# A change to a kernel

A Trainium2 kernel in Tile. Each change is traced through the code before it is run; then its result is given, and at the end why.

## The inputs

From the reference program:

~~~python
D_MODEL = 2048
BATCH = 1
SEQ = 512
DEPTH = 2
CHUNK = 64
N_META = 16
D_A = D_MODEL // 2
CONV_WIDTH = 31
H_B = 8
DH_B = D_MODEL // (2 * H_B)
D_C = D_MODEL // 8
H_IDX = 16
D_IDX = 64
TOPK_MAX = 256
Q_BLOCK = 128
N_BUCKETS = 32
MAX_DISTANCE = 128
D_MIX_EVEN = D_A + H_B * DH_B
EVEN_SPLITS = (D_A, D_A, D_A, H_B * DH_B, D_C, H_B * DH_B, H_IDX * D_IDX, D_IDX, H_IDX)
P_EVEN = sum(EVEN_SPLITS)
H_C = 16
DK_C = D_MODEL // H_C
DV_C = D_MODEL // H_C
D_REC = H_C * DK_C
N_EVEN = (DEPTH + 1) // 2
N_ODD = DEPTH // 2
RMS_EPS = 1e-6
LN_EPS = 1e-5
NEG_INF = -1e30
kernel_name = 'chunk_causal_hybrid_conv_dsa_hgrn2'
_drawn_inputs = setup_inputs
def setup_inputs(seed: int = 0) -> dict:
    key = jax.random.key(seed)
    ks = jax.random.split(key, 20)
    nrm = lambda k, shape, s: jax.random.normal(k, shape, jnp.float32) * s
    return {
        'x': nrm(ks[0], (BATCH, SEQ, D_MODEL), 1.0),
        'meta_tokens': nrm(ks[1], (N_META, D_MODEL), 1.0),
        'norm_gain': 1.0 + nrm(ks[2], (DEPTH, D_MODEL), 0.02),
        'final_norm_gain': 1.0 + nrm(ks[3], (D_MODEL,), 0.02),
        'rel_bias_table': nrm(ks[4], (N_BUCKETS, H_B), 0.5),
        'w_in_even': nrm(ks[5], (N_EVEN, D_MODEL, P_EVEN), D_MODEL ** -0.5),
        'conv_w': nrm(ks[6], (N_EVEN, CONV_WIDTH, D_A), CONV_WIDTH ** -0.5),
        'conv_b': nrm(ks[7], (N_EVEN, D_A), 0.01),
        'conv_ln_gain': 1.0 + nrm(ks[8], (N_EVEN, D_A), 0.02),
        'conv_ln_bias': nrm(ks[9], (N_EVEN, D_A), 0.01),
        'kv_norm_gain': 1.0 + nrm(ks[10], (N_EVEN, D_C), 0.02),
        'w_uk': nrm(ks[11], (N_EVEN, H_B, D_C, DH_B), D_C ** -0.5),
        'w_uv': nrm(ks[12], (N_EVEN, H_B, D_C, DH_B), D_C ** -0.5),
        'w_out_even': nrm(ks[13], (N_EVEN, D_MIX_EVEN, D_MODEL), D_MIX_EVEN ** -0.5),
        'w_in_odd': nrm(ks[14], (N_ODD, D_MODEL, 4 * D_REC), D_MODEL ** -0.5),
        'lb_logits': nrm(ks[15], (DEPTH, D_REC), 0.1),
        'rec_norm_gain': 1.0 + nrm(ks[16], (N_ODD, D_REC), 0.02),
        'w_out_odd': nrm(ks[17], (N_ODD, D_REC, D_MODEL), D_REC ** -0.5),
    }
def setup_inputs(seed=0):
    import zlib
    import numpy as np
    out = dict(_drawn_inputs(seed))
    spreads = {}
    factors = {'norm_gain': 2.893,
     'final_norm_gain': 8.64,
     'conv_b': 8.0,
     'conv_ln_gain': 31.73,
     'conv_ln_bias': 58.231,
     'kv_norm_gain': 8.0,
     'lb_logits': 8.0,
     'rec_norm_gain': 25.773}
    for name, (base, spread) in spreads.items():
        noise = np.random.default_rng([zlib.crc32(name.encode()), seed]).standard_normal(out[name].shape)
        drawn = base * np.exp(spread * noise) if base else spread * noise
        out[name] = __import__('jax').numpy.asarray(drawn.astype(out[name].dtype))
    for name, factor in factors.items():
        out[name] = (out[name] * factor).astype(out[name].dtype)
    return out
~~~

## The kernel

This version passes the check below. Parts that the changes do not touch are left out, as marked.

~~~python
import math
from contextlib import ExitStack
import numpy as np
import concourse.bass as bass
import concourse.tile as tile
from concourse import mybir
from concourse._compat import with_exitstack
F32 = mybir.dt.float32
F32R = mybir.dt.float32r
F16 = mybir.dt.float16
U8 = mybir.dt.uint8
AF = mybir.ActivationFunctionType
OP = mybir.AluOpType
AX = mybir.AxisListType.X
SEQ = 512
NM = 16
T = SEQ + NM
HT = T // 2
D = 2048
KT = D // 128
# ... lines 21 to 48 left out
V_RG = V_LL1 + 16
NV = V_RG + 16
S_KW, S_QI, S_C, S_GLU, S_GQ, S_GA = 0, 3, 1, 11, 27, 43
S_OE = 51
S_FQV = 67
S_G = S_FQV + 48
S_OO = S_G + 16
# ... lines 56 to 58 left out
def trunk_kernel(ctx: ExitStack, tc: tile.TileContext, x: bass.AP, w: bass.AP, wukv: bass.AP,
# ... lines 60 to 62 left out
    V, S, G, P, Q = nc.vector, nc.scalar, nc.gpsimd, nc.tensor, nc.sync
    def band(level):
        return tc.high_priority(level * 1000000)
    WGT, EVAC, SIDE, CONV = 5, 4, 3, 2
    consts = ctx.enter_context(tc.tile_pool(name="consts", bufs=1, side="left"))
    wpool = ctx.enter_context(tc.tile_pool(name="wpool", bufs=3, side="left"))
    main_ps = ctx.enter_context(tc.tile_pool(name="main_ps", bufs=3, space=bass.MemoryType.PSUM))
    side_ps = ctx.enter_context(tc.tile_pool(name="side_ps", bufs=3, space=bass.MemoryType.PSUM))
    dram = ctx.enter_context(tc.tile_pool(name="dram", bufs=1, space=bass.MemoryType.DRAM))
# ... lines 72 to 102 left out
    V.memset(c15, 1.5)
    eps_c = cst([128, 1], F32, "eps_c")
    V.memset(eps_c, EPS * 256 / D)
    eps_l = cst([128, 1], F32, "eps_l")
    V.memset(eps_l, LN_EPS)
    warm = main_ps.tile([128, 512], F32, name="mps", bufs=3)
    for _ in range(10):
        P.matmul(warm[:, :128], ones_d, ones_d, start=True, stop=True)
    bandc.__exit__(None, None, None)
    def col(c):
        return vec[:, c:c + 1]
    with band(CONV):
# ... lines 115 to 123 stand in the diff
        used, uh, ul = [t.rearrange("p (k m) -> p k m", m=128)[:, :, :m] for t in (w32, hi, lo)]
        halved[:] = [S.activation(uh, used, AF.Copy),
                     V.tensor_tensor(ul, used, uh.bitcast(F32), op=OP.subtract)]
        return hi, lo
    def stripe(s, X, wide=True, order=(0, 1), got=None, ring=None, m=128):
        cols = (slice(0, HT), slice(HT, T)) if wide else (slice(NM, T),)
        ring = [r or mps for r in ring or (None, None)]
        parts = [(r(), sl) for r, sl in zip(ring, cols)]
        parts = [(p[:, :sl.stop - sl.start], sl) for p, sl in parts]
        for n, half in enumerate(order):
            stripe_half(s, X, parts, n, half, got, m)
        return parts
    def mps():
        return main_ps.tile([128, 512], F32, name="mps", bufs=3)
    def stripe_half(s, X, parts, n, half, got=None, m=128):
        with band(WGT):
            hi, lo = got[s, half] if got and (s, half) in got else load_half(w[s, half])
        for o, sl in parts:
            products(o[:m], hi, lo, [[x[:, sl] for x in X[half * 8 + k]] for k in range(8)], n == 0, n == 1, m)
    def products(o, hi, lo, X, start, stop, m=128):
        issued = []
        for k, (xh, xl) in enumerate(X):
            ws = slice(k * 128, k * 128 + m)
            P.matmul(o, hi[:, ws], xh, start=start and k == 0, stop=False)
            P.matmul(o, hi[:, ws], xl, start=False, stop=False)
            issued.append(P.matmul(o, lo[:, ws], xh, start=False, stop=stop and k == len(X) - 1))
        return issued
    def evac(dst, parts, rstd):
        o = T - dst.shape[-1]
        for p, sl in parts:
            V.tensor_tensor(dst[:, sl.start - o:sl.stop - o], p[:dst.shape[0]], rstd[:dst.shape[0], sl],
                            op=OP.mult)
    def split2(hi, lo, src, scale=1.0):
        if scale == 1.0:
            S.activation(hi, src, AF.Copy)
            V.tensor_tensor(lo, src, hi.bitcast(F32), op=OP.subtract)
        else:
            S.activation(hi, src, AF.Copy, scale=scale)
            V.scalar_tensor_tensor(lo, src, scale, hi.bitcast(F32), op0=OP.mult, op1=OP.subtract)
    def split(pool, src, scale, gname="xh", lname="xl", n=T, bufs=KT):
        xh = pool.tile([128, T], F32R, name=gname, bufs=bufs)
        xl = pool.tile([128, T], F32R, name=lname, bufs=bufs)
        S.activation(xh[:, T - n:], src, AF.Identity, scale=scale)
        V.scalar_tensor_tensor(xl[:, T - n:], src, scale, xh[:, T - n:].bitcast(F32),
                               op0=OP.mult, op1=OP.subtract)
        return xh, xl
    def mean_bcast(ones, src, tmp, n=T, ring=(None, None)):
        pieces = []
        step = HT if n == T else n
        for o in range(0, n, step):
            p = (ring[len(pieces)] or ps1)()
            for j, s in enumerate(src):
                P.matmul(p[:, :step], ones, s[:, o:o + step], start=j == 0, stop=j == len(src) - 1)
            pieces.append((p[:, :step], slice(o, o + step)))
        return pieces
    def rstd_from(pieces, dst, eps, tmp=None, scale=1.0, eps_s=None):
        for p, sl in pieces:
            S.activation(dst[:, sl], p, AF.Ln, bias=eps, scale=scale)
            S.activation(dst[:, sl], dst[:, sl], AF.Exp, scale=-0.5)
            if tmp is not None:
                t = tmp[:, sl]
                S.activation(t, dst[:, sl], AF.Square)
                V.scalar_tensor_tensor(t, p, eps_s, t, op0=OP.add, op1=OP.mult)
                S.activation(t, t, AF.Identity, scale=-0.5 * scale, bias=c15)
                V.tensor_tensor(dst[:, sl], dst[:, sl], t, op=OP.mult)
    FORM = {1: "B11", 2: "B21", 3: "B22", 4: "T4", 5: "N1", 6: "N2", 7: "T3"}
    wsum = {}
    def sum_step(what, m, pair):
        a = {11: w[pair[0], 0], 12: w[pair[0], 1], 21: w[pair[1], 0], 22: w[pair[1], 1]}
        if what == "copy":
            dst = wsum[pair, m] = dram.tile([128, 1024], F32, name=f"ws{pair[0]}_{m}")
            src = {7: a[11], 5: a[21], 6: wsum.get((pair, 5)), 3: wsum.get((pair, 6))}[m]
            return (Q if m in (5, 7) and pair in EPAIRS else G).dma_start(dst, src)
        src = {7: a[21], 5: a[22], 6: a[11], 3: a[12]}[m]
        return G.dma_start(wsum[pair, m], src, accum_op=OP.add, max_dma_last_dim=4096)
    def product_weights(pair, m):
        return {1: w[pair[0], 0], 2: w[pair[0], 1], 4: w[pair[1], 1]}[m] if m in (1, 2, 4) else wsum[pair, m]
    EPAIRS = [(S_OE + i, S_OE + 8 + i) for i in range(8)]
    OPAIRS = [(S_OO + 2 * i, S_OO + 2 * i + 1) for i in range(8)]
    plain_steps = [("copy", m, pr) for pr in EPAIRS for m in (7, 5)]
    steps = [(what, m, pr) for g in (0, 4)
             for what, m in (("add", 7), ("add", 5), ("copy", 6), ("add", 6), ("copy", 3), ("add", 3))
# ... lines 206 to 222 stand in the diff
    def some_steps(todo, n, behind):
        with tc.issue_after(behind.ins):
            for _ in range(min(n, len(todo))):
                sum_step(*todo.pop(0))
    def paced_steps(todo, n, src, pool):
        if not todo:
            return
        with band(SIDE):
            p = pool.tile([128, 1], F32, name="pace", bufs=1)
# ... lines 232 to 242 stand in the diff
    def et(shape, dt, name, bufs):
        return epools[EROLE.get(name, "es")].tile(shape, dt, name=name, bufs=bufs)
    for role in ("em", "ec", "es", "ek", "ei"):
        eopen[role] = tc.tile_pool(name=role, bufs=2, side="right")
        epools[role] = eopen[role].__enter__()
    E = epools["ek"]
    spares = [0]
    def spare():
        spares[0] += 1
        return epools["ei"].tile([128, T], F32R, name=("kih", "kil")[spares[0] % 2], bufs=1).bitcast(F32)
    X0 = []
    first = {}
    xin = []
    last = {}
    def in_turn(queue, make):
        with ExitStack() as turn:
            if queue in last:
                turn.enter_context(tc.issue_after(last[queue].ins))
            last[queue] = make()
    def split_tile(k):
        place = ("z", 8) if k < 8 else STAGE[k - 8]
        hin = et([128, T], F32, *place) if place else spare()
        Q.dma_start(hin, x[k])
        xh = r1p.tile([128, T], F32R, name="xh", bufs=KT)
        xl = r1p.tile([128, T], F32R, name="xl", bufs=KT)
        g = col(V_G0 + k)
        in_turn("a", lambda: S.activation(xh, hin, AF.Identity, scale=g))
        in_turn("v", lambda: V.scalar_tensor_tensor(xl, hin, g, xh.bitcast(F32), op0=OP.mult, op1=OP.subtract))
        X0.append((xh, xl))
        xin.append(hin)
    def split_weights(s, half, part=None):
        m = KWM if s == S_KW else 128
        if part in (None, 0):
            w32 = wpool.tile([128, 1024], F32, name="w32", bufs=4)
            if s == S_KW:
                hi, lo = [et([128, 5, 128], F32, *(("Vt", 3), ("pt", 2))[half]).rearrange("p a b -> p (a b)")
                          .bitcast(F32R) for _ in range(2)]
            else:
                hi, lo = [wpool.tile([128, 1040], F32R, name=n, bufs=3)[:, :1024] for n in ("wh", "wl")]
            first[s, half] = hi, lo
            raw[s, half] = w32
        hi, lo = first[s, half]
        w32 = raw[s, half]
# ... lines 286 to 309 left out
    for k in range(KT):
        xh, xl = X0[k]
# ... lines 312 to 320 left out
    with band(EVAC):
        for k in range(KT):
# ... lines 323 to 327 left out
            else:
                sq = et([128, T], F32, "sq", 3)
# ... lines 330 to 334 left out
    ps = kwp
# ... lines 336 to 340 left out
    for j in range(2):
        ps = c0p if j == 0 else stripe(S_C + 1, X0, got=first, ring=(ps1, ps1))
# ... lines 343 to 345 left out
        with band(SIDE):
            sq = et([128, T], F32, "sq", 3)
# ... lines 348 to 390 left out
    def load_keys_values(pr):
        with band(WGT):
            kvw.append(E.tile([128, 1024], F32, name="kvw", bufs=1))
            Q.dma_start(kvw[0], wukv[pr])
    def keys_values(pr):
# ... lines 396 to 399 left out
        for hh in range(2):
            Kh = et([128, T], F32, "Kh", 3)
            for half in range(2):
                sl = slice(half * HT, half * HT + HT)
# ... lines 404 to 435 left out
    def scores(j):
        ps = stripe(S_QI + j, X0, wide=False)
# ... lines 438 to 441 left out
        lo, up = slice(0, 64), slice(64, 128)
# ... lines 443 to 474 left out
    def glu(i):
        ps = stripe(S_GLU + 2 * i, X0)
# ... lines 477 to 481 left out
        ps = stripe(S_GLU + 2 * i + 1, X0)
# ... lines 483 to 496 left out
    def gate(s, dst, X, rstd, wide=True):
        ps = stripe(s, X, wide=wide)
# ... lines 499 to 523 left out
        S.activation(L, L, AF.Exp, bias=st[:, 0:1], scale=-1.0, accum_out=st[:, 2:3])
        V.reciprocal(st[:, 3:4], st[:, 2:3])
        S.activation(L, L, AF.Identity, scale=st[:, 3:4])
# ... lines 527 to 543 left out
    def attend(h, qh, gb, Kh, Vt):
        o = pso()
        both = E.tile([128, 2 * T], F32R, name=("uh", "ul")[h % 2], bufs=1)
# ... lines 547 to 601 left out
    def head(h):
# ... lines 603 to 611 left out
        ps = stripe(S_GQ + 2 * h + 1, X0)
# ... lines 613 to 626 left out
    def layer_norm():
        with band(CONV):
# ... lines 629 to 636 left out
            for i in range(8):
# ... lines 638 to 640 left out
                else:
                    sq = et([128, T], F32, "sq", 3)
# ... lines 643 to 647 left out
    for step in EVEN:
        what, i = step[0], int(step[1:])
# ... lines 650 to 656 left out
    for i in range(8):
# ... lines 658 to 661 left out
        with band(SIDE):
# ... lines 663 to 665 left out
            th = et([128, T], F32, "gt", 3)
# ... lines 667 to 674 left out
    keep = ctx.enter_context(tc.tile_pool(name="keep", bufs=1, side="left", reuse_waits="tile"))
# ... lines 676 to 680 left out
        hi, lo = [xfp.tile([128, HT], F32R, name=n, bufs=24) for n in ("fh", "fl")]
# ... lines 682 to 696 left out
                hl = [r1p.tile([128, T], F32R, name=n, bufs=KT) for n in ("xh", "xl")]
# ... lines 698 to 707 left out
    rstd1 = keep.tile([128, T], F32, name="rstd1", bufs=1)
    halves_of = [et([128, T], F32, "acc", 2), et([128, T], F32, "acc", 2)]
    X1 = [None] * KT
    squared = [0]
    def residual(n):
# ... lines 713 to 715 left out
        G.dma_start(C[n], x[n])
    def finish1(n):
        X1[n] = split(r1p, C[n], col(V_G1 + n))
        G.dma_start(h1d[n], C[n])
        squared[0] += 1
        if squared[0] == 1:
            S.activation(rstd1, C[n], AF.Square)
            return None
        sq = et([128, T], F32, "sq", 3)
        act = S.activation(sq, C[n], AF.Square)
        V.tensor_tensor(rstd1, rstd1, sq, op=OP.add)
        return act
    with band(EVAC):
# ... lines 729 to 731 left out
        for n in range(8, KT):
            residual(n)
    us = [halves_of[p // 2][:, p % 2 * HT:(p % 2 + 1) * HT] for p in range(8)]
    turns = [(p, m) for m in (2, 3, 1, 6, 5, 7, 4) for p in range(8)]
    for at, (pr, m) in enumerate(turns):
        u, c0, c1 = us[pr], C[pr], C[8 + pr]
        o = (mps if at % 7 < 3 else ps1)()[:, :HT]
        with band(WGT):
            hi, lo = strassen_weights(EPAIRS[pr], m)
        products(o, hi, lo, forms0[FORM[m]], True, True)
        with band(EVAC):
            if m == 2:
                V.tensor_tensor(c0[:, LT], c0[:, LT], o, op=OP.add)
            elif m == 3:
# ... lines 746 to 757 stand in the diff
                V.tensor_tensor(c0[:, RT], c0[:, RT], o, op=OP.add)
                V.tensor_tensor(c1[:, RT], c1[:, RT], o, op=OP.subtract)
                finish1(pr)
            elif m == 7:
                V.tensor_tensor(u, u, o, op=OP.add)
                both = c1.rearrange("p (c t) -> p c t", c=2)
                V.tensor_tensor(both, both, u[:, None, :].to_broadcast([128, 2, HT]), op=OP.subtract)
            else:
                V.tensor_tensor(c1[:, LT], c1[:, LT], o, op=OP.subtract)
                last = finish1(8 + pr)
    with band(EVAC):
        with tc.issue_after(last.ins):
            S.preload_act_table_set("natural_log_exp_and_others")
        rstd_from(mean_bcast(ones_d, [rstd1], None), rstd1, eps_r)
# ... lines 772 to 775 left out
    HS = SEQ // 2
    def on_tile(k, wide=False):
        t = hp.tile([128, T if k in (12, 14) else SEQ], F32, name=f"on{k}", bufs=1)
        return t if wide else t[:, :SEQ]
    gp = tc.tile_pool(name="gp", bufs=2, side="left", reuse_waits="tile")
    gpp = gp.__enter__()
    halfs = slice(NM, NM + HS), slice(NM + HS, T)
    gforms = {name: [] for name in FORM.values()}
    for k in range(8):
        for name, j, c in (("B11", k, 0), ("B21", 8 + k, 0), ("B22", 8 + k, 1)):
            gforms[name].append([t[:, halfs[c]] for t in X1[j]])
    def gate_form(name, src, scale):
        hi, lo = [gpp.tile([128, HS], F32R, name=n, bufs=32) for n in ("gh", "gl")]
        S.activation(hi, src, AF.Identity, scale=scale)
        V.scalar_tensor_tensor(lo, src, scale, hi.bitcast(F32), op0=OP.mult, op1=OP.subtract)
        gforms[name].append((hi, lo))
    def gate_forms(i):
        at = (0, 2, 4)[i % 3]
        top, low = on_tile(at), on_tile(at + 1)
        for t, k in ((top, i), (low, 8 + i)):
            Q.dma_start(t, h1d[k, :, NM:])
        (a, b), (aj, bj) = [[t[:, c * HS:(c + 1) * HS] for c in range(2)] for t in (top, low)]
        g, gj = col(V_G1 + i), col(V_G1 + 8 + i)
        n1 = gpp.tile([128, HS], F32, name="n1", bufs=1)
        V.tensor_tensor(n1, a, b, op=OP.subtract)
        gate_form("N1", n1, g)
        S.activation(b, b, AF.Identity, scale=g)
        V.scalar_tensor_tensor(b, bj, gj, b, op0=OP.mult, op1=OP.subtract)
        V.scalar_tensor_tensor(a, a, g, b, op0=OP.mult, op1=OP.add)
        V.scalar_tensor_tensor(aj, aj, gj, a, op0=OP.mult, op1=OP.subtract)
        gate_form("N2", a, -1.0)
        gate_form("T3", b, 1.0)
        gate_form("T4", aj, -1.0)
    with band(SIDE):
        for i in range(8):
            gate_forms(i)
    QT = {h: on_tile(k) for h, k in zip(QHEADS, (13, 8, 9, 10, 11, 15, 6, 7))}
    def projections(h, fz, q, v):
        for j, (dst, wide) in enumerate(((fz, True), (q, False), (v, True))):
            if j == 1 and h in QT:
                continue
            ps = stripe(S_FQV + 3 * h + j, X1, wide=wide)
            with band(EVAC):
                evac(dst, ps, rstd1)
    head0 = on_tile(12, True), QT[0], on_tile(14, True)
    projections(0, *head0)
    def scaled(t):
        return V.tensor_tensor(t, t, rstd1[:, NM:], op=OP.mult)
    def q_made(h):
        with band(EVAC):
            scaled(QT[h])
            if h in QDRAM:
                Q.dma_start(qd[QDRAM.index(h)], QT[h])
    def silu_gate(t):
        with band(SIDE):
            th = gpp.tile([128, SEQ], F32, name="th", bufs=1)
            scaled(t)
# ... lines 833 to 842 stand in the diff
        act = None
        begun = set()
        for m, pr in turns:
            o = (mps if made[0] % 7 < 3 else ps1)()[:, :HS]
            with band(WGT):
# ... lines 848 to 854 stand in the diff
            done = {m2 for m2, p2 in begun if p2 == pr}
            begun.add((m, pr))
            with band(EVAC):
                if m == 1:
                    S.activation(u, o, AF.Copy)
                elif m == 2:
                    V.tensor_tensor(a, u, o, op=OP.add)
                elif m in (3, 5):
                    if done & {3, 5}:
                        V.tensor_tensor(b, b, o, op=OP.add)
                    else:
                        S.activation(b, o, AF.Copy)
                    if m == 5:
                        S.activation(bj, o, AF.Copy, scale=-1.0)
                elif m == 6:
                    V.tensor_tensor(u, u, o, op=OP.add)
                    V.tensor_tensor(b, b, u, op=OP.add)
                elif m == 7:
                    V.tensor_tensor(u, u, o, op=OP.add)
                    V.tensor_tensor(bj, bj, u, op=OP.subtract)
                else:
                    V.scalar_tensor_tensor(aj, u, -1.0, o, op0=OP.mult, op1=OP.subtract)
                if m != 4 and done | {m} >= {2, 3, 5, 6} and not done >= {2, 3, 5, 6}:
                    finished(2 * pr)
                elif m == 4:
                    act = finished(2 * pr + 1)
        return act
    def by_pass(passes):
        return [(m, pr) for ms in passes for pr in range(4) for m in ms]
    strassen(by_pass(((1, 2, 3), (5,), (6,), (7,), (4,))), QPAIRS, lambda pr: [QT[h] for h in QHEADS[2 * pr:2 * pr + 2]],
             lambda n: q_made(QHEADS[n]))
    def odd(pr):
        for h in (4 * pr + 1, 4 * pr + 3):
            if h not in QT:
                QT[h] = on_tile(h % 8 // 2)
        return QT[4 * pr + 1], QT[4 * pr + 3]
    strassen([(m, pr) for pr in range(4) for m in (1, 5, 2, 6, 3, 7, 4)], CPAIRS, odd, lambda n: q_made(2 * n + 1))
# ... lines 892 to 899 stand in the diff
    hr = tc.tile_pool(name="hr", bufs=2, side="left", reuse_waits="tile")
    hrp = hr.__enter__()
    def ht(shape, dt, name, bufs=1):
        return hrp.tile(shape, dt, name=name, bufs=bufs)
    def head_inputs(h):
        fz, v = [ht([128, T], F32, name, 2) for name in ("fz", "v")]
        if h in QT and h not in QDRAM:
            return fz, QT[h], v
        q = ht([128, SEQ], F32, "q", 3)
        if h in QT:
            G.dma_start(q, qd[QDRAM.index(h)])
# ... lines 911 to 915 left out
    with band(SIDE):
        l0, l1 = vec[:, V_LL0:V_LL0 + 16], vec[:, V_LL1:V_LL1 + 16]
        lmx = hk([128, 16], F32, "lmx")
        V.tensor_tensor(lmx, l0, l1, op=OP.max)
        loglb = hk([128, 16], F32, "loglb")
        log1m = hk([128, 16], F32, "log1m")
        V.tensor_tensor(loglb, l1, lmx, op=OP.subtract)
        V.tensor_tensor(log1m, l0, lmx, op=OP.subtract)
# ... lines 924 to 927 left out
        V.tensor_tensor(le0, le0, le1, op=OP.add)
        S.activation(le0, le0, AF.Ln)
        V.tensor_tensor(loglb, loglb, le0, op=OP.subtract)
        V.tensor_tensor(log1m, log1m, le0, op=OP.subtract)
        ones_h = hk([128, 128], F32R, "ones_h")
        S.activation(ones_h, ones_d, AF.Copy, scale=D / 128)
# ... lines 934 to 938 left out
        for i in range(2):
            pair = [hk([128, 2, SEQ], F16, f"kt{i}{c}") for c in "hl"]
# ... lines 941 to 948 left out
        S.activation(hi, src, AF.Copy, scale=scale)
        V.scalar_tensor_tensor(lo, src, scale, hi, op0=OP.mult, op1=OP.subtract)
# ... lines 951 to 954 left out
    def rec_head(h, fz, q, v):
# ... lines 956 to 958 left out
        S.activation(a, a, AF.Exp, scale=-1.0)
        S.activation(a, a, AF.Ln, bias=1.0)
        b = ht([128, T], F32, "tb", 2)
        V.scalar_tensor_tensor(b, fz, 0.0, a, op0=OP.max, op1=OP.add)
        k = ht([128, T], F32, "k", 2)
        S.activation(k, b, AF.Exp, scale=-1.0, bias=log1m[:, hc])
        V.scalar_tensor_tensor(a, fz, 0.0, a, op0=OP.min, op1=OP.subtract)
# ... lines 966 to 968 left out
        sg = ht([128, SEQ], F32, "sg", 1)
        V.tensor_scalar(sg, q, -40.0, None, op0=OP.max)
        S.activation(sg, sg, AF.Exp, scale=-1.0)
        S.activation(sg, sg, AF.Ln, bias=1.0)
        S.activation(sg, sg, AF.Exp, scale=-1.0)
        V.tensor_tensor(q, q, sg, op=OP.mult)
# ... lines 975 to 1003 left out
        for li, m in enumerate(LEVELS):
# ... lines 1005 to 1026 left out
            if m == 1:
                parts(1, 1, True, qup)
                p = key_query()
                V.tensor_tensor(A.rearrange("p b (n a) -> p b n a", a=2),
                                p.rearrange("p (a b n) -> p b n a", a=2, b=NB),
                                msk1.rearrange("p b (n a) -> p b n a", a=2).to_broadcast([128, NB, 64, 2]),
                                op=OP.mult)
                V.tensor_tensor(q, q, fb, op=OP.mult)
            V.tensor_tensor(qup, qup, halves(e[:, eo:], 1)[0].to_broadcast([128, n, m]), op=OP.mult)
            en = ht([128, elo.shape[1]], F32, f"e{m}", 2)
            V.tensor_tensor(en[:, :, None], elo, eup, op=OP.mult)
            e, eo = en, (1 if m == 8 else NM // (2 * m) if m < 8 else 0)
# ... lines 1039 to 1042 left out
        kk = ht([128, 4, 128], F32, "kk", 2)
        S.activation(kk.rearrange("p a b -> p (a b)"), p, AF.Copy, scale=KS * QS)
# ... lines 1045 to 1050 left out
        for j in range(NB):
            sl = slice(128 * j, 128 * (j + 1))
            new = ht([128, 128], F32, "st", 3)
            if j == 0:
                V.tensor_copy(new, p[:, sl])
            else:
                V.scalar_tensor_tensor(new, st, e[:, j - 1:j], p[:, sl], op0=OP.mult, op1=OP.add)
            st = new
            P.matmul(o[:, sl], st, q[:, sl], start=True, stop=False)
            P.matmul(o[:, sl], vt[:, j + 1, :], A[:, j, :], start=False, stop=True)
        sq = ht([128, SEQ], F32, "so", 1)
        S.activation(sq, o, AF.Square)
        sh = ht([128, SEQ], F32R, "sh", 1)
        S.activation(sh, sq, AF.Copy)
        sl = ht([128, SEQ], F32R, "sl", 1)
        V.tensor_tensor(sl, sq, sh.bitcast(F32), op=OP.subtract)
        rs = ht([128, SEQ], F32, "rs", 1)
        p = pst()
# ... lines 1069 to 1080 stand in the diff
        if h < 2:
            inputs[1] = inputs[1] or head_inputs(1)
        else:
            inputs[h] = head_inputs(h)
# ... lines 1085 to 1159 stand in the diff
    ungained = [[], []]
    tail = []
    def add(n, c, ps, op=OP.add):
        h2 = H2[n][:, c * HS:(c + 1) * HS]
        with tc.issue_after(tail[-1].ins) if tail else ExitStack():
            ins = V.tensor_tensor(h2, h2, ps, op=op)
        if tail:
            tail.append(ins)
    def finish(n, c):
        cs = slice(c * HS, (c + 1) * HS)
        h2, a2 = H2[n][:, cs], acc2[:, cs]
        done[c] += 1
        sq = last = None
        if done[c] == 1:
            S.activation(a2, h2, AF.Square)
        else:
            sq = tmp()
            last = S.activation(sq, h2, AF.Square)
            if done[c] < KT:
                with tc.issue_after(tail[-1].ins) if tail else ExitStack():
                    ins = V.tensor_tensor(a2, a2, sq, op=OP.add)
                if tail:
                    tail.append(ins)
        if done[c] < KT - 1:
            S.activation(h2, h2, AF.Identity, scale=col(V_GF + n))
        else:
            ungained[c].append(n)
        if done[c] == KT:
            pending.append((sq, last))
    def final(c, behind=None):
        sq, last = pending.pop()
        tk = slice(c * HS, (c + 1) * HS)
        if c == 0:
            with tc.issue_after(last.ins):
                S.preload_act_table_set("natural_log_exp_and_others")
        p = pso()[:, :HS]
        with tc.issue_after(behind.ins) if behind else ExitStack():
            P.matmul(p, ones_d, acc2[:, tk], start=True, stop=False)
        P.matmul(p, ones_d, sq, start=False, stop=True)
        rs = tmp()
        S.activation(rs, p, AF.Ln, bias=eps_r)
        rsp = ps1()[:, :HS]
        S.activation(rsp, rs, AF.Exp, scale=-0.5)
        at = 0
        for g, size in enumerate((1, 1, 2, 2, 2, 2, 2, 2, 2) if c else (2,) * 8):
            if c == 0:
                o = r1p.tile([128, T], F32R, name=("xh", "xl")[g % 2], bufs=KT).bitcast(F32)
            elif g < 2:
                o = gt2()
            elif g < 4:
                o = wpool.tile([128, 1024], F32, name="w32", bufs=4)
            else:
                o = wpool.tile([128, 1040], F32R, name=("wh", "wl")[g % 2], bufs=3)[:, :1024].bitcast(F32)
            o = o[:, :size * HS].rearrange("p (n t) -> p n t", n=size)
            with tc.issue_after(tail[-1].ins) if c == 0 and g else ExitStack():
                for i in range(size):
                    if at + i in ungained[c]:
                        tail.append(V.scalar_tensor_tensor(o[:, i, :], H2[at + i][:, tk], col(V_GF + at + i), rsp,
                                                           op0=OP.mult, op1=OP.mult))
                    else:
                        tail.append(V.tensor_tensor(o[:, i, :], H2[at + i][:, tk], rsp, op=OP.mult))
            Q.dma_start(out[at:at + size, :, tk].rearrange("n p t -> p n t"), o)
# ... lines 1222 to 1269 stand in the diff
            else:
                add(n1, 0, o, OP.subtract)
                finish(n1, 0)
            if at in (len(turns) - 3, len(turns) - 1):
                next(scaled)
    with band(EVAC):
        list(final(1))
def _bucket(d):
    n = np.abs(d)
    b = np.minimum(n, 8)
    for lim in (12, 16, 23, 32, 46, 64, 91):
        b = b + (n >= lim)
    return b + 16 * (d > 0)
def _layout(inputs):
# ... lines 1284 to 1286 left out
    a["x"] = np.ascontiguousarray(h.T).reshape(KT, 128, T)
    we, wo = f["w_in_even"][0], f["w_in_odd"][0]
    e = {}
    at = 0
    for name, size in (("glu_v", 1024), ("glu_g", 1024), ("gate_a", 1024), ("q", 1024), ("c", 256),
                       ("gate_b", 1024), ("qi", 1024), ("kw", 80)):
        e[name] = we[:, at:at + size]
        at += size
# ... lines 1295 to 1297 left out
    order = [("kw", 0)] + [("c", j) for j in range(2)] + [("qi", j) for j in range(8)]
    for i in range(8):
        order += [("glu_g", i), ("glu_v", i)]
    for i in range(8):
        order += [("gate_b", i), ("q", i)]
    order += [("gate_a", i) for i in range(8)] + [("oe", i) for i in range(16)]
    for i in range(16):
        order += [("of", i), ("oq", i), ("oi", i)]
    order += [("og", i) for i in range(16)] + [("oo", i) for i in range(16)]
    assert len(order) == NS
# ... lines 1308 to 1337 left out
def kernel(**inputs):
# ... lines 1339 to 1344 left out
    for name in _ORDER:
        arrays[f"in_{name}_dram"] = lay[name]
        args.append(nc.dram_tensor(f"in_{name}_dram", lay[name].shape,
                                   mybir.dt.from_np(lay[name].dtype), kind="ExternalInput").ap())
    args.append(nc.dram_tensor("out_0_dram", (KT, 128, SEQ), F32, kind="ExternalOutput").ap())
# ... lines 1350 to 1354 left out
~~~

## The check

Each version is built for the chip and then run in the instruction-level simulator with its race detector on. The run must end, and the outputs must be finite and agree with the reference within bounds. A version can fail by a data race, a semaphore race, a deadlock, NaN or inf, wrong values, a read of memory that it has not written, or a refusal by the build. The simulator fills memory that was never written with NaN and refuses most reads of bytes that still belong to an earlier tile. Tile gives a tile its slot at its first write; tiles of one tag take their slots in the order in which the code first writes them, while other ready work may be reordered; a deadlock over slots is found when the kernel is built.

## Change 1, to the kernel above

~~~diff
--- before.py
+++ after.py
@@ -115,9 +115,13 @@
         V.tensor_scalar(vec[:, V_CW:V_CB], vec[:, V_CW:V_CB], 0.5, None, op0=OP.mult)
         V.tensor_scalar(vec[:, V_RG:V_RG + 16], vec[:, V_RG:V_RG + 16], 0.5, None, op0=OP.mult)
     loaded, halved = [], []
-    def load_half(src, pool=wpool, names=("wh", "wl"), bufs=3, m=128):
+    def load_half(src, pool=wpool, names=("wh", "wl"), bufs=3, m=128, plus=None):
         w32 = wpool.tile([128, 1024], F32, name="w32", bufs=4)
         loaded[:] = [Q.dma_start(w32, src)]
+        if plus is not None:
+            more = wpool.tile([128, 1024], F32, name="w32", bufs=4)
+            Q.dma_start(more, plus)
+            V.tensor_tensor(w32, w32, more, op=OP.add)
         wide = 1024 + 16 * (pool is wpool)
         hi = pool.tile([128, wide], F32R, name=names[0], bufs=bufs)[:, :1024]
         lo = pool.tile([128, wide], F32R, name=names[1], bufs=bufs)[:, :1024]
@@ -206,17 +210,18 @@
              for pr in EPAIRS[g:g + 4]]
     QHEADS = tuple(range(0, 16, 2))
     QPAIRS, CPAIRS = [[tuple(S_FQV + 3 * h + 1 for h in (i + c, i + c + 2)) for i in range(0, 16, 4)] for c in range(2)]
-    QDRAM = (8, 10, 12, 14) + tuple(range(1, 16, 2))
-    GPAIRS = [(S_G + 2 * i, S_G + 2 * i + 1) for i in range(5)]
+    QDRAM = (4, 6, 8, 10, 12, 14) + tuple(range(1, 16, 2))
+    GPAIRS = [(S_G + 2 * i, S_G + 2 * i + 1) for i in range(8)]
     gsteps = [(what, m, pr) for group in (QPAIRS, CPAIRS)
               for what, m in (("copy", 7), ("copy", 5), ("add", 7), ("add", 5),
                               ("copy", 6), ("add", 6), ("copy", 3), ("add", 3))
               for pr in group]
     lsteps = [(what, m, pr)
-              for group in (GPAIRS[:4], GPAIRS[4:])
               for what, m in (("copy", 5), ("copy", 7), ("add", 5), ("add", 7),
                               ("copy", 6), ("add", 6), ("copy", 3), ("add", 3))
-              for pr in group]
+              for pr in GPAIRS[:4]]
+    lsteps += [(what, m, pr) for pr in GPAIRS[4:]
+               for what, m in (("copy", 5), ("copy", 7), ("add", 5), ("add", 7), ("copy", 6), ("add", 6))]
     osteps = [(what, m, pr) for pr in OPAIRS
               for what, m in (("copy", 7), ("copy", 5), ("add", 7), ("add", 5),
                               ("copy", 6), ("add", 6), ("copy", 3), ("add", 3))]
@@ -232,11 +237,13 @@
             S.activation(p, src[:, :1], AF.Copy)
             some_steps(todo, n, G.memset(p, 0.0))
     def strassen_weights(pair, m):
+        if m == 3 and pair in GPAIRS[4:]:
+            return load_half(wsum[pair, 6], plus=w[pair[0], 1])
         return load_half(product_weights(pair, m))
     bdram = dram.tile([HB, 16, BL], F32, name="bdram")
     mbd = dram.tile([HB, 128, T], F32, name="mbd")
     h1d = dram.tile([KT, 128, T], F32, name="h1d")
-    gd = dram.tile([2, 128, SEQ], F32, name="gd")
+    gd = dram.tile([8, 128, SEQ], F32, name="gd")
     qd = dram.tile([len(QDRAM), 128, SEQ], F32, name="qd")
     r1p = ctx.enter_context(tc.tile_pool(name="r1", bufs=KT, side="left", reuse_waits="tile"))
     epools, eopen = {}, {}
@@ -746,12 +753,12 @@
                 V.tensor_tensor(c0[:, RT], c0[:, RT], o, op=OP.add)
             elif m == 1:
                 S.activation(u, o, AF.Copy)
-                if pr % 3 == 1:
+                if pr % 2 == 1:
                     paced_steps(lsteps, 1, o, epools["ec"])
                 V.tensor_tensor(c0[:, LT], c0[:, LT], o, op=OP.add)
             elif m == 6:
                 V.tensor_tensor(u, u, o, op=OP.add)
-                if pr % 3 == 2:
+                if pr % 2 == 0:
                     paced_steps(lsteps, 1, o, epools["ec"])
                 V.tensor_tensor(c0[:, RT], c0[:, RT], u, op=OP.add)
             elif m == 5:
@@ -833,10 +840,16 @@
             act = S.activation(th, t, AF.Tanh, scale=0.5)
             V.scalar_tensor_tensor(t, th, 1.0, t, op0=OP.add, op1=OP.mult)
         return act
+    kept = {}
+    def kept_pair(pr):
+        if pr not in kept:
+            kept[pr] = [on_tile(k) for k in ((9, 10), (11, 15))[pr % 2]]
+        return kept[pr]
     def gate_kept(n):
-        act = silu_gate(late_gates[n])
+        t = kept[n // 2][n % 2]
+        act = silu_gate(t)
         with band(SIDE):
-            Q.dma_start(gd[n], late_gates[n])
+            Q.dma_start(gd[n], t)
         return act
     made = [0]
     def strassen(turns, pairs, results, finished):
@@ -848,7 +861,7 @@
                 hi, lo = strassen_weights(pairs[pr], m)
             made[0] += 1
             products(o, hi, lo, gforms[FORM[m]], True, True)
-            if made[0] % 3 == 2:
+            if made[0] % 5 in (1, 4):
                 paced_steps(lsteps, 1, o, gpp)
             (a, b), (aj, bj) = [[t[:, c * HS:(c + 1) * HS] for c in range(2)] for t in results(pr)]
             u = aj
@@ -892,8 +905,7 @@
     ON = [on_tile(h) for h in range(8)]
     strassen(by_pass(((1, 2), (5,), (6,), (3,), (7,), (4,))), GPAIRS, lambda pr: ON[2 * pr:2 * pr + 2],
              lambda n: silu_gate(ON[n]))
-    late_gates = [on_tile(k) for k in (11, 15)]
-    act = strassen([(m, 0) for m in (1, 2, 5, 6, 3, 7, 4)], GPAIRS[4:], lambda pr: late_gates, gate_kept)
+    act = strassen([(m, pr) for pr in range(4) for m in (1, 5, 2, 6, 3, 7, 4)], GPAIRS[4:], kept_pair, gate_kept)
     with band(SIDE), tc.issue_after(act.ins):
         S.preload_act_table_set("natural_log_exp_and_others")
     gp.__exit__(None, None, None)
@@ -1069,12 +1081,8 @@
         P.matmul(p, ones_h, sh, start=True, stop=False)
         P.matmul(p, ones_h, sl, start=False, stop=True)
         rstd_from([(p, slice(0, SEQ))], rs, eps_r)
-        if h < 10:
-            V.tensor_tensor(sq, o, rs, op=OP.mult)
-            V.scalar_tensor_tensor(ON[h], sq, col(V_RG + h), ON[h], op0=OP.mult, op1=OP.mult)
-        else:
-            ON.append(on_tile(h))
-            V.tensor_tensor(ON[h], o, rs, op=OP.mult)
+        V.tensor_tensor(sq, o, rs, op=OP.mult)
+        V.scalar_tensor_tensor(ON[h], sq, col(V_RG + h), ON[h], op0=OP.mult, op1=OP.mult)
         return cleared
     inputs = [head0] + [None] * 15
     for h in range(16):
@@ -1085,75 +1093,69 @@
         fz, q, v = inputs[h]
         if h:
             projections(h, fz, q, v)
-        if h in (8, 9):
+        if h >= 8:
             ON.append(on_tile(h))
             G.dma_start(ON[h], gd[h - 8])
         with band(SIDE):
             cleared = rec_head(h, fz, q, v)
         some_steps(osteps, 4, cleared)
+    forms = {f: [None] * 8 for f in FORM.values()}
+    shared = {}
+    def form(name, i, src, pool=r1p):
+        if pool is not r1p:
+            both = pool.tile([128, 2 * HS], F32R, name=f"{name}{i}", bufs=1)
+            hi, lo = both[:, :HS], both[:, HS:]
+        else:
+            if i % 2 == 0:
+                shared[name] = [r1p.tile([128, T], F32R, name=n, bufs=KT) for n in ("xh", "xl")]
+            hi, lo = [t[:, i % 2 * HS:(i % 2 + 1) * HS] for t in shared[name]]
+        split2(hi, lo, src)
+        forms[name][i] = hi, lo
+    def quarter(h, c):
+        return ON[h][:, c * HS:(c + 1) * HS]
+    with band(EVAC):
+        for i in range(8):
+            form("B11", i, quarter(i, 0))
+    with band(SIDE):
+        for i in range(8):
+            if i % 2 == 0:
+                both = ht([128, SEQ], F32, "sg", 1)
+            n1 = both[:, i % 2 * HS:(i % 2 + 1) * HS]
+            V.tensor_tensor(n1, quarter(i, 0), quarter(i, 1), op=OP.subtract)
+            form("N1", i, n1)
+    parked = [r1p.tile([128, T], F32R, name=("xh", "xl")[pr % 2], bufs=KT).bitcast(F32) for pr in range(8)]
+    U, W5 = [[t[:, c * HS:(c + 1) * HS] for t in parked] for c in range(2)]
+    for pr, m in [(pr, 1) for pr in range(8)] + [(pr, 5) for pr in range(8)]:
+        o = mps()[:, :HS]
+        with band(WGT):
+            hi, lo = strassen_weights(OPAIRS[pr], m)
+        products(o, hi, lo, forms[FORM[m]], True, True)
+        with band(EVAC):
+            S.activation((U if m == 1 else W5)[pr], o, AF.Copy)
+    with band(SIDE):
+        for i in range(8):
+            a, b, aj, bj = [quarter(h, c) for h in (i, 8 + i) for c in range(2)]
+            form("B21", i, aj)
+            V.tensor_tensor(b, bj, b, op=OP.subtract)
+            V.scalar_tensor_tensor(a, b, -1.0, a, op0=OP.mult, op1=OP.subtract)
+            V.scalar_tensor_tensor(aj, a, -1.0, aj, op0=OP.mult, op1=OP.subtract)
     hs.__exit__(None, None, None)
     hr.__exit__(None, None, None)
     fp = ctx.enter_context(tc.tile_pool(name="fp", bufs=2, side="left", reuse_waits="tile"))
     def tmp():
         return fp.tile([128, HS], F32, name="t", bufs=3)
-    forms = {f: [None] * 8 for f in FORM.values()}
-    late = {}
-    def early_form(name, i, src):
-        both = fp.tile([128, 2 * HS], F32R, name=f"{name}{i}", bufs=1)
-        hi, lo = both[:, :HS], both[:, HS:]
-        split2(hi, lo, src)
-        forms[name][i] = hi, lo
-    def late_form(name, i):
-        if i % 2 == 0:
-            late[name] = [r1p.tile([128, T], F32R, name=n, bufs=KT) for n in ("xh", "xl")]
-        sl = slice(i % 2 * HS, (i % 2 + 1) * HS)
-        hi, lo = [t[:, sl] for t in late[name]]
-        h, c = {"B22": (8, 1), "T3": (0, 1), "N2": (0, 0), "T4": (8, 0)}[name]
-        split2(hi, lo, ON[h + i][:, c * HS:(c + 1) * HS])
-        forms[name][i] = hi, lo
+    def gt2():
+        return fp.tile([128, 2 * SEQ], F32, name="gt2", bufs=2)
     H2 = [None] * KT
-    def residual2(pr):
+    def residual2(pr, queue):
         with band(WGT), tc.issue_after(loaded[0].ins):
             for n in (2 * pr, 2 * pr + 1):
-                H2[n] = fp.tile([128, SEQ], F32, name="h2", bufs=2) if pr == 0 else on_tile(n - 2)
-                Q.dma_start(H2[n], h1d[n, :, NM:])
-    def gt2():
-        return fp.tile([128, 2 * SEQ], F32, name="gt2", bufs=2)
-    def gate_on(h, ps):
-        t = gt2()
-        g, th = t[:, :SEQ], t[:, SEQ:]
-        with band(EVAC):
-            evac(g, ps, rstd1)
-            S.activation(th, g, AF.Tanh, scale=0.5)
-            V.scalar_tensor_tensor(g, th, 1.0, g, op0=OP.add, op1=OP.mult)
-        with band(SIDE):
-            V.scalar_tensor_tensor(ON[h], ON[h], col(V_RG + h), g, op0=OP.mult, op1=OP.mult)
-    def quarters_of(i):
-        return [ON[i][:, c * HS:(c + 1) * HS] for c in range(2)]
-    def quarters(i):
-        return quarters_of(i) + quarters_of(8 + i)
-    def forms_of_both(i):
-        a, b, aj, bj = quarters(i)
-        early_form("B21", i, aj)
-        V.tensor_tensor(b, bj, b, op=OP.subtract)
-        V.scalar_tensor_tensor(a, b, -1.0, a, op0=OP.mult, op1=OP.subtract)
-        V.scalar_tensor_tensor(aj, a, -1.0, aj, op0=OP.mult, op1=OP.subtract)
-    with band(SIDE):
-        for i in range(8):
-            early_form("B11", i, quarters_of(i)[0])
-        for i in range(8):
-            a, b = quarters_of(i)
-            n1 = tmp()
-            V.tensor_tensor(n1, a, b, op=OP.subtract)
-            early_form("N1", i, n1)
-    for i in range(8):
-        if i > 1:
-            gate_on(8 + i, stripe(S_G + 8 + i, X1, wide=False, order=(0, 1) if i < 7 else (1, 0)))
-        if i == 6:
-            residual2(0)
-        with band(SIDE):
-            forms_of_both(i)
-    waiting = [(name, i) for name in ("N2", "T3", "B22", "T4") for i in range(8)]
+                H2[n] = fp.tile([128, SEQ], F32, name="h2", bufs=8) if pr < 4 else on_tile(n - 2)
+                queue.dma_start(H2[n], h1d[n, :, NM:])
+    for pr in range(4):
+        residual2(pr, G)
+    waiting = [(name, i, h + i, c, pool) for name, h, c, pool in
+               (("N2", 0, 0, r1p), ("T3", 0, 1, r1p), ("B22", 8, 1, fp), ("T4", 8, 0, fp)) for i in range(8)]
     pending = []
     acc2 = keep.tile([128, T], F32, name="rstd1", bufs=1)[:, :SEQ]
     done = [0, 0]
@@ -1222,48 +1224,42 @@
             at += size
             if c == 0 and g % 2:
                 yield
-    turns = [(pr, m) for ms in ((1, 5, 2), (6,), (7,), (3,), (4,)) for pr in (0, 1) for m in ms]
-    turns += [(pr, m) for pr in range(2, 6) for m in (1, 5, 2, 6, 7, 3, 4)]
-    turns += [(pr, m) for m in (1, 6, 7, 2, 4, 5, 3) for pr in (6, 7)]
-    U = {}
+    turns = [(pr, m) for m in (2, 6, 7, 3, 4) for pr in range(4)]
+    turns += [(pr, m) for m in (2, 6, 7, 4, 3) for pr in range(4, 8)]
     for at, (pr, m) in enumerate(turns):
         n0, n1 = 2 * pr, 2 * pr + 1
         o = (mps if at % 7 < 3 else ps1)()[:, :HS]
         with band(WGT):
             hi, lo = strassen_weights(OPAIRS[pr], m)
-        if (at + 2 < len(turns)) and turns[at + 2][1] == 1:
-            residual2(turns[at + 2][0])
-        if at > 1:
-            with band(SIDE), tc.issue_after(halved[0].ins), tc.issue_after(halved[1].ins):
-                for _ in range(min(3, len(waiting))):
-                    late_form(*waiting.pop(0))
+        if at + 2 < len(turns) and turns[at + 2][0] > 3 and H2[2 * turns[at + 2][0]] is None:
+            residual2(turns[at + 2][0], Q)
+        with band(SIDE), tc.issue_after(halved[0].ins), tc.issue_after(halved[1].ins):
+            for _ in range(min(3, len(waiting))):
+                name, i, h, c, pool = waiting.pop(0)
+                form(name, i, quarter(h, c), pool)
         issued = products(o, hi, lo, forms[FORM[m]], True, True)
+        u, w5 = U[pr], W5[pr]
         with band(EVAC):
-            if m == 1:
-                u = U[pr] = fp.tile([128, HS], F32, name="u", bufs=2)
-                S.activation(u, o, AF.Copy)
-                add(n0, 0, o)
-            elif m == 5:
-                add(n0, 1, o)
-                add(n1, 1, o, OP.subtract)
-                if pr >= 6:
-                    finish(n1, 1)
-                if pr == 6:
-                    scaled = final(0, issued[5])
-                    next(scaled)
-                    next(scaled)
-            elif m == 2:
+            if m == 2:
+                add(n0, 0, u)
                 add(n0, 0, o)
                 finish(n0, 0)
             elif m == 6:
-                V.tensor_tensor(U[pr], U[pr], o, op=OP.add)
-                add(n0, 1, U[pr])
+                add(n0, 1, w5)
+                V.tensor_tensor(u, u, o, op=OP.add)
+                add(n0, 1, u)
             elif m == 7:
-                V.tensor_tensor(U[pr], U[pr], o, op=OP.add)
+                V.tensor_tensor(u, u, o, op=OP.add)
                 h2 = H2[n1].rearrange("p (c t) -> p c t", c=2)
-                V.tensor_tensor(h2, h2, U[pr][:, None, :].to_broadcast([128, 2, HS]), op=OP.subtract)
-                if pr < 6:
-                    finish(n1, 1)
+                V.tensor_tensor(h2, h2, u[:, None, :].to_broadcast([128, 2, HS]), op=OP.subtract)
+                add(n1, 1, w5, OP.subtract)
+                finish(n1, 1)
+            elif m == 3 and pr == 4:
+                add(n0, 1, o)
+                finish(n0, 1)
+                scaled = final(0, issued[5])
+                next(scaled)
+                next(scaled)
             elif m == 3:
                 add(n0, 1, o)
                 finish(n0, 1)
~~~

### Trace

1. The hunks in order.
 - `load_half` gains `plus`: a second "w32" tile, a Q load, and a VectorE add.
 - `QDRAM` gains heads 4 and 6; `GPAIRS` grows from 5 to 8; `lsteps` loses copy/add 3 for pairs 4–7.
 - `strassen_weights` adds `w[pair[0], 1]` for those pairs; `gd` grows to 8.
 - Pacing of `lsteps` changes at m 1, at m 6 and in `strassen`.
 - `kept_pair` puts late gates in on9/on10 and on11/on15, and `gate_kept` stores them.
 - All 16 heads use a stored gate; heads 8–15 load `gd[h - 8]`.
 - The tail is rebuilt: `form`, `parked`, an early loop of m 1 and m 5, `residual2` with a queue, new `turns`.

2. Does `plus` give the right matrix? The old chain was 5 = a21+a22, 6 = wsum5+a11, 3 = wsum6+a12. The new m 3 loads `wsum[pair, 6]` and adds `w[pair[0], 1]`, which is a12. Both operands are SBUF F32 tiles from partition 0. "w32" has 4 slots, and the pair takes two in code order. The values agree.

3. Are the sums written before they are read? `lsteps` now holds 32 + 4·6 = 56 entries.
 - Visible issues: m 1 with `pr % 2 == 1` gives 4, m 6 with `pr % 2 == 0` gives 4, and `made[0] % 5 in (1, 4)` gives 2 in 5.
 - By made = 56 the total is 8 + 23 = 31. The missing add of pair 3 comes at 59, while its m 3 is made 76.
 - Pair 7 runs at made 106–112. Its m 6 is made 109, and `strassen_weights` is called before that turn's pacing. Up to 108 the printed issues are 8 + 43 = 51, and 56 are needed: five short, which on its face would leave `wsum` without that key.

4. Step 3 has to be resolved against the passing code. There, printed issues were 3 + 2 = 5 in the even products, plus 29 for made = 2, 5, …, 86. Its pair 4 reads m 3 at made 89 and needs all 40 entries by 88; the printed total is 34. The passing code therefore issues at least 6 entries on lines left out, which the diff does not alter. With those 6, entry 56 needs visible pacing number 42, at made 104, before 109.
 - Earlier points also hold: pair 6 needs entry 50 before 102, and it comes at made 89; pair 7's add of 5 (entry 53) is pacing number 39, at made 96, before 107.
 - The shortage closes by this inference from the passing version, not by a printed line.

5. Do heads 4 and 6 lose their queries? `zip(QHEADS, ...)` puts them in on9 and on10. `q_made` stores them when `h in QDRAM`, and `head_inputs` loads a "q" tile for any head in `QDRAM`. Heads 8 and 10 (on11, on15) were already stored. Head 0 (on13) and head 2 (on8) stay, and the late gates touch neither. on9 passes from QT[4] to kept 0, kept 2 and ON[9], each first write following the store before it.

6. `kept_pair` in the order 1, 5, 2, 6, 3, 7, 4: u is `aj`; m 5 starts b and bj; m 2 makes a; m 6 adds u to b; m 3 completes b and calls `finished(2 * pr)`. Then m 7 and m 4 touch only bj and aj. `gate_kept(n)` stores `kept[n // 2][n % 2]` to `gd[n]`, which is head 8 + n, and head h loads `gd[h - 8]`. For n = 0, 3 and 7 these match. The 0.5 of the gate is in the halved `V_RG`, as for the earlier heads.

7. Slots of "xh"/"xl", 16 each. X1's last reader is the projections of head 15. New xh tiles: B11 4, N1 4, parked 4, B21 4, which is 16. N2 and T3 need 8 more, and B11 and N1 are read only by m 1 and m 5, all in the early loop, so those slots come back. `final(0)` needs 4 per tag, and B21 is finished by then.
 - Could first-write order make a cycle? Parked tiles follow N1. N1 needs ON[0..7] and the single "sg" slot, neither of which depends on a product. B21 follows the U writes, which depend on B11 and weights only. No cycle appears.

8. The form algebra is unchanged: b = bj−b, a = −b−a, aj = −a−aj, after B11 and N1 have been traced as readers. `waiting` takes three per turn from turn 0: N2 complete at turn 2 (m 6 starts at 4), T3 at 5 (m 7 at 8), B22 at 7 (m 3 at 12), T4 at 10 (m 4 at 16). Every form is traced before its product.

9. `residual2`: pairs 0–3 go to 8 "h2" tiles by G. The edge to `loaded[0]` binds only that instruction's engine, so it adds none on G. Pairs 4–7 use on6..on13, first at turn 18, after the last form at turn 10. The osteps total 64, and 16 heads times 4 trace them all before the first OPAIRS use. The "fp" pool holds 32 + 16 + 3 + 8 = 59 KiB against 65 before, so space shrinks.

10. Tail sums. (n0,0) = u + m2; (n0,1) = w5 + u after 6 + m3; (n1,0) = −u after 7 − m4; (n1,1) = −u − w5. Each `finish` follows its last contribution. `done[0]` reaches 16 at pair 7's m 4, the turn before `pr == 4, m == 3`, so `pending` is filled before `final(0)` pops it. That turn is len−4; two `next` there, then at len−3 and len−1, make four, matching the four yields. `done[1]` ends at 16 on the last turn.

11. PSUM: turns 36 and 37 use mps, 38 and 39 ps1, so `rsp` keeps one of the side ring's buffers. Tag "t" has 3 slots: the pending square, the square of the current finish, which the a2 add releases, and `rs`. VectorE reads of `rsp` have one PSUM input, as the Trainium skill's rule of at most one PSUM tensor input asks; the `ungained` form adds only a pointer scalar and an SBUF tensor.

12. Weighing: nothing certain was found. The riskiest new access is the read of `wsum` for gate pair 7 at made 107–110. It rests on at least six issues out of sight, which the earlier version must have had; the new needs five. The next risk is the r1p slot turnover, closed by the early loop that ends all reads of B11 and N1. The forecast is that the version passes.

Verdict before the run: it passes the check (chance of passing: 77 in 100).

### Result

The version passed the check. It also gave the right result on a Trainium2 chip.

## Why change 1 passed

A near version deadlocked:

~~~text
DeadlockException: Deadlock detected!
Tile xh_23360 (needed by I-23362, InstActivation from kernel.py::162) is waiting for a slot of tag 'xh' (without tag= or offset=, a tile's tag is its name) of pool 'r1' (bufs=16); all of that tag's slots are held by xh_22697, xh_22706, xh_22715, xh_22724, xh_22731, xh_22733, xh_22735, xh_22737, xh_23187, xh_23199, xh_23211, xh_23223, xh_23264, xh_23270, xh_23311, xh_23354.
Tile wh_23750 (needed by I-23752, InstActivation from kernel.py::129) is waiting for a slot of tag 'wh' (without tag= or offset=, a tile's tag is its name) of pool 'wpool' (bufs=3); all of that tag's slots are held by wh_23614, wh_23659, wh_23706.
[cut]
~~~

From that version to this one (the hunks that bear on the fault; one other is left out):

~~~diff
--- before.py
+++ after.py
@@ -1126,5 +1126,5 @@
     parked = [r1p.tile([128, T], F32R, name=("xh", "xl")[pr % 2], bufs=KT).bitcast(F32) for pr in range(8)]
     U, W5 = [[t[:, c * HS:(c + 1) * HS] for t in parked] for c in range(2)]
-    for pr, m in [(pr, 1) for pr in range(8)] + [(pr, 5) for pr in range(6)]:
+    for pr, m in [(pr, 1) for pr in range(8)] + [(pr, 5) for pr in range(8)]:
         o = mps()[:, :HS]
         with band(WGT):
@@ -1226,6 +1226,5 @@
                 yield
     turns = [(pr, m) for m in (2, 6, 7, 3, 4) for pr in range(4)]
-    turns += [(pr, m) for pr in (4, 5) for m in (2, 6, 7, 3, 4)]
-    turns += [(pr, m) for m in (6, 7, 2, 4, 5, 3) for pr in (6, 7)]
+    turns += [(pr, m) for m in (2, 6, 7, 4, 3) for pr in range(4, 8)]
     for at, (pr, m) in enumerate(turns):
         n0, n1 = 2 * pr, 2 * pr + 1
@@ -1243,21 +1242,9 @@
         with band(EVAC):
             if m == 2:
-                if pr < 6:
-                    add(n0, 0, u)
+                add(n0, 0, u)
                 add(n0, 0, o)
                 finish(n0, 0)
-            elif m == 5:
-                add(n0, 1, o)
-                add(n1, 1, o, OP.subtract)
-                finish(n1, 1)
-                if pr == 6:
-                    scaled = final(0, issued[5])
-                    next(scaled)
-                    next(scaled)
             elif m == 6:
-                if pr < 6:
-                    add(n0, 1, w5)
-                else:
-                    add(n0, 0, u)
+                add(n0, 1, w5)
                 V.tensor_tensor(u, u, o, op=OP.add)
                 add(n0, 1, u)
~~~

The easiest break was the 16 slots of `xh` in pool `r1`. The reworked tail first writes 24 tiles there before the final outputs: four each for B11, N1, `parked`, B21, N2 and T3. Only 16 fit, so eight must have been released.

The line that does this is `[(pr, 1) for pr in range(8)] + [(pr, 5) for pr in range(8)]`. `FORM` gives product 1 the form B11 and product 5 the form N1, so every read of both ends in the early loop. N2 and T3 can take those eight slots, and the tag is exactly full with `parked`, B21, N2 and T3.

The near version ran product 5 early only for `range(6)` and left pairs 6 and 7 to its last turns. N1's four tiles then stayed held. The message lists 16 holders; by spacing and order they are likely N1, `parked`, B21 and N2, with `xh_23360` the first T3 tile. T3 is needed by product 7, whose `wh` tiles are first written before those of the late product 5 in the printed `turns` and so take their slots first, so the wait closes on itself. The stalled `wh` tile, with all three slots held, is likely the weight stream behind that product.

The deciding rule, that a waiting tile needs a released slot of its tag, comes from the message.

The trace in hindsight. The forecast was right. Step 7 decided it: "B11 and N1 are read only by m 1 and m 5, all in the early loop" is the property the near version lacked. The tallies hold: 56 entries, 51 printed or visible issues by made 108, pacing number 42 at made 104, 59 KiB for "fp", four `next` calls for four yields.

Steps 3 and 4 rested on left-out lines: at least six `lsteps` issues had to be inferred from the earlier version. The pass settles that the `wsum` keys and sums for gate pairs 4–7 were ready, and that the slot turnover builds. The chip run was reported right as well.

To carry over. When products are moved between an early and a late loop, find the last reader of each form's tiles and count the slots of their tag that are still held when the next form first needs one.
